# A change to a kernel

A Trainium2 kernel in raw Bass. Each change is traced through the code before it is run; then its result is given, and at the end why.

## The inputs

From the reference program:

~~~python
D_MODEL = 1024
BATCH = 1
SEQ = 256
DEPTH = 2
CHUNK = 64
Q_BLOCK = 128
RMS_EPS = 1e-6
FOX_HEADS = 4
FOX_HEAD_DIM = 64
DSA_HEADS = 4
DSA_HEAD_DIM = 64
DSA_KV_RANK = 128
IDX_HEADS = 8
IDX_HEAD_DIM = 32
IDX_TOPK = 256
RWKV_HEADS = 8
RWKV_HEAD_DIM = 64
RWKV_W_LORA = 64
RWKV_A_LORA = 64
RWKV_V_LORA = 32
RWKV_G_LORA = 128
RWKV_LN_EPS = 64e-5
FOX_W = FOX_HEADS * FOX_HEAD_DIM
DSA_W = DSA_HEADS * DSA_HEAD_DIM
RWKV_W = RWKV_HEADS * RWKV_HEAD_DIM
N_BRANCH = 3
GATE_W = N_BRANCH * D_MODEL
D_FF_DENSE = 2816
N_EXPERTS = 8
TOP_K_EXPERTS = 2
D_FF_EXPERT = 3584
FOX_COLS = (FOX_W, FOX_W, FOX_W, FOX_HEADS)
DSA_COLS = (DSA_W, DSA_KV_RANK, IDX_HEADS * IDX_HEAD_DIM, IDX_HEAD_DIM, IDX_HEADS)
RWKV_COLS = (RWKV_W, RWKV_W, RWKV_W, RWKV_W_LORA, RWKV_A_LORA, RWKV_G_LORA)
FOX_IN = sum(FOX_COLS)
DSA_IN = sum(DSA_COLS)
RWKV_IN = sum(RWKV_COLS)
D_IN = FOX_IN + DSA_IN + RWKV_IN + GATE_W
kernel_name = "hybrid_fox_dsa_rwkv7_moe_trunk"
~~~

The reference program's inputs, by name, type and shape:

~~~text
x: float32 [1, 256, 1024]
w_in: float32 [2, 1024, 6316]
b_gate: float32 [2, 3072]
g_mix: float32 [2, 1024]
fox_f_bias: float32 [2, 4]
dsa_kv_norm: float32 [2, 128]
dsa_w_uk: float32 [2, 4, 64, 128]
dsa_w_uv: float32 [2, 4, 128, 64]
rwkv_mu: float32 [2, 1792]
rwkv_w0: float32 [2, 512]
rwkv_w_up: float32 [2, 64, 512]
rwkv_a0: float32 [2, 512]
rwkv_a_up: float32 [2, 64, 512]
rwkv_g_up: float32 [2, 128, 512]
rwkv_k_k: float32 [2, 512]
rwkv_k_a: float32 [2, 512]
rwkv_r_k: float32 [2, 8, 64]
rwkv_ln_g: float32 [2, 512]
rwkv_ln_b: float32 [2, 512]
vres_down: float32 [1, 1024, 32]
vres_mu: float32 [1, 32]
vres_up: float32 [1, 32, 512]
vres_v0: float32 [1, 512]
p_fox: float32 [2, 256, 1024]
p_dsa: float32 [2, 256, 1024]
p_rwkv: float32 [2, 512, 1024]
w_out: float32 [2, 1024, 1024]
g_ffn: float32 [2, 1024]
ffn_w_gate: float32 [1, 1024, 2816]
ffn_w_up: float32 [1, 1024, 2816]
ffn_w_down: float32 [1, 2816, 1024]
router_w: float32 [1, 1024, 8]
router_b: float32 [1, 8]
moe_w_gate: float32 [1, 8, 1024, 3584]
moe_w_up: float32 [1, 8, 1024, 3584]
moe_w_down: float32 [1, 8, 3584, 1024]
g_final: float32 [1024]
~~~

## The kernel

This version passes the check below. Parts that the changes do not touch are left out, as marked.

~~~python
from contextlib import ExitStack
import concourse.bass as bass
from concourse import mybir
F32 = mybir.dt.float32
I32 = mybir.dt.int32
ALU = mybir.AluOpType
ACT = mybir.ActivationFunctionType
AX = mybir.AxisListType.X
PE_ENGINE = mybir.EngineType.PE
P = 128
D = 1024
KD = D // P
T = 256
NT = T // P
DEPTH = 2
HC = 64
NC = T // HC
NLEV = 6
EPS = 1e-6
FH, DH, RH, IH = 4, 4, 8, 8
HD = 64
TOPK = min(256, T // 4)
W_FOX = FH * HD
W_DSA = DH * HD
W_RW = RH * HD
KV = 128
# ... lines 27 to 30 left out
FF = 2816
NE = 8
FFE = 3584
NITEM = 16
LN_EPS = 64e-5
DECAY = 0.6065306597126334
NEG = -1e30
SLOT = KD * 512
CAP = 96
NG = CAP // 32
HALVES = ((0, 512), (2048, 384))
NLOAD = 24
NSMALL = 17
def trunk(nc, a, out):
    ctx = ExitStack()
    with ctx:
# ... lines 47 to 49 left out
        def place(name, shape, at=None, dt=F32):
            n = 4
            for s in shape[1:]:
                n *= s
            if at is None:
                at = cursor[0]
                cursor[0] = (at + n + 31) // 32 * 32
            assert at + n <= end, (name, at + n, end)
            return nc.alloc_sbuf_tensor_at(name, shape, dt, offset=at)
        def overlay(at, limit, items):
            made = {}
            for name, shape in items:
                n = 4
                for s in shape[1:]:
                    n *= s
                made[name] = place(name, shape, at)
                at += (n + 31) // 32 * 32
                assert at <= limit, (name, at, limit)
            return made
# ... lines 69 to 83 left out
        cst = place("cst", [P, 8])
        junk = place("junk", [P, 1])
        rs = place("rs", [P, T])
        VA = place("VA", [P, P])
        VB = place("VB", [P, 64])
# ... lines 89 to 106 left out
        NS, NSE = 3, 8
# ... lines 108 to 116 left out
        rg = r1 + 15424
# ... lines 118 to 120 left out
        AR, BK = R3["AR"], R3["BK"]
        R3 = overlay(ra + 8192, ra + 16384, [("Gv", [P, NT, W_RW]), ("yT", [P, 4, T])])
        Gv, yT = R3["Gv"], R3["yT"]
        rb = ra + 16384
# ... lines 125 to 132 left out
        rq = rb + 16384
# ... lines 134 to 138 left out
        SA = place("SA", [P, NT, W_RW], rq)
        Gs = place("Gs", [P, W_RW], rq + 8192)
        rv = rq + 16384
        R4 = overlay(rv, end, [("vf", [P, 4, T]), ("oF", [P, 2, T]), ("oD", [P, 2, T]), ("vt", [P, NT, W_RW]),
                               ("Zs", [P, 3, 4, HD]), ("zf", [P, 4, 3]), ("kinv", [P, T]), ("ginv", [P, T])])
        vf, oF, oD, vt, Zs, zf, kinv, ginv = (R4[n] for n in ("vf", "oF", "oD", "vt", "Zs", "zf", "kinv", "ginv"))
        lev128 = place("lev128", [P, NLEV, P], rv + 8192)
        tri128 = place("tri128", [P, 2, P], rv + 8192 + 3072)
        A3 = overlay(rg, rq + 16384, [("L0", [P, 4, P]), ("L1", [P, 4, T]), ("PT0", [P, 4, T]),
                                      ("PT1", [P, 4, P]), ("fq", [P, 2, T]), ("fk", [P, 2, T]),
                                      ("fv", [P, NT, W_FOX]), ("ql", [P, 4, T]), ("ol", [P, 4, T]),
                                      ("rel", [P, 2, 512]), ("dq", [P, 2, T]),
                                      ("fz", [P, T]), ("ft", [P, T]), ("F8", [P, T]),
                                      ("nF8", [P, T]), ("cc", [P, T]), ("ccs", [P, T]),
                                      ("cn", [P, T]), ("ct", [P, NT, P]), ("iq", [P, 2, T]),
                                      ("ik", [P, T]), ("iw", [P, NT, IH]),
                                      ("sc", [P, NT, T]), ("wk", [P, NT, T]), ("eq", [P, NT, T]),
                                      ("cs", [P, NT, T]), ("m8", [P, NT, 8]), ("cnt", [P, NT]),
                                      ("st", [P, 4, 4, 4]), ("crin", [P, T]), ("wrep", [P, KD, P])])
        L0, L1b, PT0, PT1, fq, fk, fv, ql, ol, rel, dq = (A3[n] for n in (
            "L0", "L1", "PT0", "PT1", "fq", "fk", "fv", "ql", "ol", "rel", "dq"))
        fz, ft, F8, nF8, cc, ccs, cn, ct, iq, ik, iw = (A3[n] for n in (
            "fz", "ft", "F8", "nF8", "cc", "ccs", "cn", "ct", "iq", "ik", "iw"))
        sc, wk, eq, cs, m8, cnt, st, crin, wrep = (A3[n] for n in (
            "sc", "wk", "eq", "cs", "m8", "cnt", "st", "crin", "wrep"))
        wf = place("wf", [P, KD, P], rg + 2048)
        nsqs = [place("nsq0", [P, KD, T], rg), place("nsq1", [P, KD, T], moe0)]
        bon = sq[:, 0:4, :]
        gg = sq[:, 4:8, :]
        xt = place("xt", [P, NT, D], r1)
        rows = place("rows", [P, 2, P], rq)
        iota_i = place("iota_i", [P, P], rv + 12288, dt=I32)
        pidx_i = place("pidx_i", [P, 1], rv + 12800, dt=I32)
        E = overlay(moe0, end, [("ht", [P, NT, D]), ("xg", [P, KD, CAP]), ("Ys", [P, NG, 256]),
# ... lines 173 to 184 left out
        F = overlay(lora0, lora1, [("gs", [P, NG, 512]), ("av", [P, NG, 512])])
        gs, av = F["gs"], F["av"]
        aT = place("aT", [P, NG, 4, P], sq0)
        banks = [ctx.enter_context(nc.psum_tensor(f"bank{i}", [P, 512], F32)) for i in range(8)]
        def sem(name):
            return ctx.enter_context(nc.semaphore(name))
        S = {n: sem(n) for n in (
# ... lines 192 to 205 left out
        def need(eng, name, value):
            assert value > 0
            eng.wait_ge(S[name], value)
        def stepper(eng, name):
            n = [0]
            def step(ins):
                ins.then_inc(S[name], 1)
                n[0] += 1
            def sync():
                if n[0]:
                    eng.wait_ge(S[name], n[0])
            return step, sync
# ... lines 218 to 220 left out
        ring = [8]
        def open_bank(pe, name, b=None):
            if b is None:
                b = turn[0] % ring[0]
                turn[0] += 1
            if fills[b]:
                pe.wait_ge(bank_done[b], fills[b])
            fills[b] += 1
            filling[name] = (b, fills[b])
            return banks[b]
        def close_bank(ins, name):
            ins.then_inc(bank_full[filling[name][0]], 1)
        def take(eng, name):
            b, n = filling[name]
            eng.wait_ge(bank_full[b], n)
            return banks[b]
        def done(ins, name):
            ins.then_inc(bank_done[filling[name][0]], 1)
        def need_sb(eng, name):
            b, n = filling[name]
            eng.wait_ge(bank_done[b], n)
        sturn = [0]
        loads = [0] * NSE
        load_at = {}
        def open_slot(pe, name):
            s = sturn[0] % NS
            sturn[0] += 1
            loads[s] += 1
            load_at[name] = (s, loads[s])
            pe.wait_ge(slot_full[s], 16 * loads[s])
            return slots[s]
        released = {}
        def free_slot(name, bank_name):
            b, n = filling[bank_name]
            released[name] = (bank_full[b], n)
        w_in = a["w_in"]
        def c3(t, k, n):
            return t[:, 0:k * n].rearrange("p (k n) -> p k n", k=k)
        def v2(bank):
            return bank[:, :].rearrange("p (m t) -> p m t", m=2)
        def v4(bank):
            return bank[:, :].rearrange("p (m t) -> p m t", m=4)
        block = ctx.enter_context(nc.Block())
        DOWN0 = FF // 512 + 1
        GI = 2
        DI = FF // 512
        loop_fill = {}
        @block.tensor
        def _(pe):
# ... lines 270 to 284 left out
            def norm(n):
                b = open_bank(pe, f"ss{n}")
                for g in range(4):
                    ins = squares(b, n, g, sq)
                close_bank(ins, f"ss{n}")
            def squares(b, n, g, src):
                need(pe, "squares", 4 * n + g + 1)
                for k in range(2 * g, 2 * g + 2):
                    ins = mm(b[:, 0:T], ones[:, :], src[:, k, :], start=k == 0, stop=k == KD - 1)
                return ins
            def first_pair(name, w, n):
                b = v2(open_bank(pe, name))
                for k in range(KD):
                    need(pe, "h_ready", KD * n + k + 1)
                    mm(b[:, 0, :], w[:, k, 0:P], h[:, k, :], start=k == 0, stop=k == KD - 1)
                ins = unit(b[:, 1, :], w, P, P)
                close_bank(ins, name)
            def unit(o, w, c, n, rhs=h, nk=KD):
                for k in range(nk):
                    ins = mm(o, w[:, k, c:c + n], rhs[:, k, :], start=k == 0, stop=k == nk - 1)
                return ins
            def pair(name, w, c, wide=P):
                b = v2(open_bank(pe, name))
                unit(b[:, 0, :], w, c, P)
                ins = unit(b[:, 1, :], w, c + P, P)
                close_bank(ins, name)
                return ins
            def tokens(o, w, c, n):
                for tt in range(NT):
                    for k in range(KD):
                        ins = mm(o[:, tt, 0:n], h[:, k, tt * P:(tt + 1) * P], w[:, k, c:c + n],
                                 start=k == 0, stop=k == KD - 1)
                return ins
            def probs_t(nm):
                need(pe, "p_ready", 2 * (2 * l + (nm == "d")) + 1)
                n = f"{l}{nm}t0"
                b = v4(open_bank(pe, n))
                for hh in range(4):
                    ins = nc.tensor.transpose(b[:, hh, :], L0[:, hh, :], ident[:, :])
                close_bank(ins, n)
                need(pe, "p_ready", 2 * (2 * l + (nm == "d")) + 2)
                for kb in range(2):
                    n = f"{l}{nm}t{1 + kb}"
                    b = v4(open_bank(pe, n))
                    for hh in range(4):
                        ins = nc.tensor.transpose(b[:, hh, :], L1b[:, hh, kb * P:(kb + 1) * P], ident[:, :])
                    close_bank(ins, n)
            for l in range(DEPTH):
                L = f"{l}"
# ... lines 334 to 356 left out
                for k in range(KD):
                    ins = mm(b[:, 0, :], wrep[:, k, :], h[:, k, :], start=k == 0, stop=k == KD - 1)
                close_bank(ins, L + "ik")
                b = open_bank(pe, L + "iw")
                bw = b[:, 0:2 * IH].rearrange("p (t e) -> p t e", t=2)
                close_bank(tokens(bw, w, 288, IH), L + "iw")
                free_slot(L + "w3", L + "iw")
                need_sb(pe, L + "iq")
                need_sb(pe, L + "ik")
                for qt in range(NT):
                    nk = P * (qt + 1)
                    rb = [open_bank(pe, f"{l}rel{qt}{r}") for r in range(4)]
                    for j in range(2):
                        for r in range(4):
                            o = 32 * r
                            ins = mm(rb[r][:, j * nk:(j + 1) * nk], iq[o:o + 32, j, qt * P:(qt + 1) * P],
                                     ik[o:o + 32, 0:nk], start=True, stop=True)
                            if j:
                                close_bank(ins, f"{l}rel{qt}{r}")
                b = open_bank(pe, L + "css")
                need(pe, "css", l + 1)
                close_bank(mm(b[:, 0:T], ones[:, :], ccs[:, :], start=True, stop=True), L + "css")
                need_sb(pe, L + "dq")
                if l == 0:
                    need(pe, "smallw_in", 16 * NSMALL)
                qb = [v2(open_bank(pe, f"{l}ql{j}")) for j in range(2)]
                for g in range(2):
                    for j in range(2):
                        ins = mm(qb[j][:, g, :], w_uk[64 * j:64 * j + 64, l, g, :], dq[64 * j:64 * j + 64, g, :],
                                 start=True, stop=True)
                        if g:
                            close_bank(ins, f"{l}ql{j}")
                w = c3(open_slot(pe, L + "w4"), KD, 512)
                pair(L + "r0", w, 0)
                pair(L + "r1", w, 256)
                free_slot(L + "w4", L + "r1")
                need_sb(pe, L + "fq")
                need_sb(pe, L + "fk")
# ... lines 395 to 434 left out
                free_slot(L + "w6", L + "v1")
                w = c3(open_slot(pe, L + "w7"), KD, 256)
                pair(L + "wg", w, 0)
                free_slot(L + "w7", L + "wg")
                if l:
                    b = open_bank(pe, L + "vl")
                    close_bank(unit(b[0:32, 0:T], v_down, 0, 32), L + "vl")
                need(pe, "cn_ready", l + 1)
                b = open_bank(pe, L + "ct")
                for j in range(NT):
                    ins = nc.tensor.transpose(b[:, j * P:(j + 1) * P], cn[:, j * P:(j + 1) * P], ident[:, :])
                close_bank(ins, L + "ct")
                need_sb(pe, L + "ql0")
                need_sb(pe, L + "ql1")
                for qt in range(NT):
                    for odd in range(2):
                        n = f"{l}dl{2 * qt + odd}"
                        b = v2(open_bank(pe, n))
                        for j in range(2):
                            ins = mm(b[:, j, 0:P * (qt + 1)], ql[:, 2 * j + odd, qt * P:(qt + 1) * P],
                                     cn[:, 0:P * (qt + 1)], start=True, stop=True)
                        close_bank(ins, n)
                probs_t("d")
                need_sb(pe, L + "ct")
                for i in range(3):
                    need_sb(pe, f"{l}dt{i}")
# ... lines 461 to 471 left out
                    p0 = 64 * (hh % 2)
                    ins = mm(b[p0:p0 + 64, hh // 2, :], w_uv[:, l, hh, :], ol[:, hh, :], start=True, stop=True)
                close_bank(ins, L + "do")
                ring[0] = 6
                half = {}
                def gate_half(u, j):
                    if u % 2 == 0 and j == 0:
                        half["w"] = c3(open_slot(pe, f"{l}g{u // 2}"), KD, 512)
                    n = f"{l}gt{u}"
                    if j == 0:
                        half["b"] = v2(open_bank(pe, n, 6 + u % 2))
                    ins = unit(half["b"][:, j, :], half["w"], 256 * (u % 2) + P * j, P)
                    if j:
                        close_bank(ins, n)
                        if u % 2:
                            free_slot(f"{l}g{u // 2}", n)
                def gate_unit(u):
                    gate_half(u, 0)
                    gate_half(u, 1)
                gate_unit(0)
                need(pe, "tanh_ready", 2 * l + 1)
                for g in range(2):
                    zb = [v2(open_bank(pe, f"{l}{nm}{g}")) for nm in ("zw", "za")]
# ... lines 495 to 545 left out
                def hs(q):
                    return slice(64 * q, 64 * q + 64)
                def head(u, j):
                    return slice((2 * j + u) * HD, (2 * j + u + 1) * HD)
                def col(u, j):
                    return slice((4 * u + j) * HD, (4 * u + j + 1) * HD)
# ... lines 552 to 572 left out
                def product(name, tt, lhs, rhs):
                    b = open_bank(pe, name)
                    for m in range(8):
                        for q in range(2):
                            ins = mm(b[hs(q), m * HC:(m + 1) * HC], lhs(q, m), rhs(q, m), start=True, stop=True)
                    close_bank(ins, name)
                for lev in range(NLEV):
# ... lines 580 to 592 left out
                            product(f"{l}Gv{tt}", tt, lambda q, m: Bm[hs(q), tt, m // 4, m % 4, 2, :],
                                    lambda q, m: vt[hs(q), tt, head(m // 4, m % 4)])
                        continue
                    gate_half(5 + lev, 0)
                    for tt in range(NT):
                        need_sb(pe, f"{l}x{lev}{tt}")
                        product(f"{l}z{lev}{tt}", tt, lambda q, m: Xs[hs(q), tt, m, :],
                                lambda q, m: Tt[hs(q), tt, m, :])
                        if lev < NLEV - 1:
                            product(f"{l}y{lev}{tt}", tt, lambda q, m: Tt[hs(q), tt, m, :],
                                    lambda q, m: Xs[hs(q), tt, m, :])
                    gate_half(5 + lev, 1)
                gate_unit(11)
                wb = c3(open_slot(pe, L + "pa"), 4, D)
                def branch(nm, src, off, nk, g, w):
                    n = f"{l}{nm}{g}"
                    b = v2(open_bank(pe, n, 6 + g % 2))
                    for j in range(2):
                        m = 2 * g + j
                        for k in range(nk):
                            ins = mm(b[:, j, :], w[:, off + k, m * P:(m + 1) * P], src[:, k, :],
                                     start=k == 0, stop=k == nk - 1)
                    close_bank(ins, n)
# ... lines 616 to 618 left out
                need_sb(pe, L + "do")
                def filler():
                    nm, src, off, g = fill.pop(0)
                    if nm == "pd" and g == 0:
                        pe.wait_ge(slot_full[load_at[L + "pa"][0]], 16 * load_at[L + "pa"][1])
                    branch(nm, src, off, 2, g, wb)
                    if not fill:
                        free_slot(L + "pa", f"{l}pd3")
                for tt in range(NT):
                    need_sb(pe, f"{l}z{NLEV - 1}{tt}")
                    need_sb(pe, f"{l}Gv{tt}")
                    need_sb(pe, f"{l}bt{tt}")
                    need_sb(pe, f"{l}kt{tt}")
# ... lines 632 to 677 left out
                for tt in range(NT):
                    for j in range(4):
                        o = (4 * tt + j) * HC
                        for u, q in quads:
                            mm(yb[q][hs(u), o:o + HC], SA[hs(q), tt, col(u, j)], Bm[hs(q), tt, u, j, 1, :],
                               start=tt == 0 and j == 0, stop=False, skip_group_check=True)
                        for u, q in quads:
                            ins = mm(yb[q][hs(u), o:o + HC], vt[hs(q), tt, head(u, j)], Bm[hs(q), tt, u, j, 3, :],
                                     start=False, stop=tt == 1 and j == 3, skip_group_check=True)
                            if tt and j == 3 and (u, q) in quads[2:]:
                                close_bank(ins, f"{l}Y{q}")
                filler()
                for nm in ("Y0", "Y1", "Yz0", "Yz1"):
                    need_sb(pe, L + nm)
                for g in range(2):
# ... lines 693 to 699 left out
                    ins = mm(b[32 * j:32 * j + 32, 0:T], hsel[:, :], ysq[:, j, :], start=True, stop=True)
                close_bank(ins, L + "gv")
                assert not fill
                need(pe, "ginv", l + 1)
                gb = [open_bank(pe, f"{l}gb{j}") for j in range(4)]
                for j in range(4):
                    r = slice(32 * j, 32 * j + 32)
                    ins = mm(gb[j][:, 0:T], lgw[r, l, :], ginv[r, :], start=True, stop=True)
                    close_bank(ins, f"{l}gb{j}")
                ring[0] = 8
                w = c3(open_slot(pe, L + "pb"), 4, D)
                for g in range(4):
                    n = f"{l}pr{g}"
# ... lines 713 to 740 left out
                if l == 0:
# ... lines 742 to 746 left out
                    def dense(i, nf, first, last):
                        sl3 = [(sturn[0] + s) % NS for s in range(3)]
                        for s, name in enumerate(("gate", "up")):
# ... lines 750 to 752 left out
                            for g in range(nf // 2):
# ... lines 754 to 756 left out
                                unit(b[:, 0, :], w, 256 * g, P)
                                unit(b[:, 1, :], w, 256 * g + P, P).then_inc(bank_full[bi], 1)
                        si = sl3[2]
                        pe.wait_ge(slot_full[si], 16 * (loads[si] + 1) + i * 16)
# ... lines 761 to 820 left out
            def gather():
                for half in range(2):
                    b = banks[half]
                    for j in range(4):
                        m = 4 * half + j
                        for tt in range(NT):
                            ins = mm(b[:, j * CAP:(j + 1) * CAP], ht[:, tt, m * P:(m + 1) * P], Sl[:, tt, :],
                                     start=tt == 0, stop=tt == NT - 1)
                    ins.then_inc(S["xg_full"], 1)
# ... lines 830 to 836 left out
                def slot(n):
                    si, r = n % NSE, n // NSE
                    pe.wait_ge(slot_full[si], i * 48 + 16 * (loads[si] + r + 1))
                    return slots[si]
# ... lines 841 to 854 left out
                def turned(half):
                    nb_ = HALVES[half][1] // P
                    for g in range(NG):
                        pe.wait_ge(S["av_done"], i * 6 + (3 + 3 * half + g + 1))
                        for b in range(nb_):
                            ins = nc.tensor.transpose(banks[3 + g][:, b * P:(b + 1) * P], av[:, g, b * P:(b + 1) * P],
                                                      ident[:, :])
                        ins.then_inc(S["t_full"], 1)
# ... lines 863 to 878 left out
                def gate_bank(g):
                    if g == 0:
                        pe.wait_ge(S["xg_done"], i * 2 + 2)
                    elif g == 2:
                        pe.wait_ge(S["x_done"], i * 4 + 1)
                def up_bank(g):
                    pe.wait_ge(S["x_done"], i * 4 + (g + 2))
                def gate_bank_again(g):
                    pe.wait_ge(S["gs_done"], i * 6 + (g + 1))
# ... lines 888 to 936 left out
        def _(sp):
            def vec(tile, row, ap):
                n = ap.shape[0]
                sp.dma_start(rows[row:row + n, tile, :], ap).then_inc(S["rows_in"], 16)
            def lk(ap):
                return ap.rearrange("l (k p) -> (l k) p", p=P)
# ... lines 943 to 958 left out
            def load(name, width, views):
                s, n = load_at[name]
                if (s, n - 1) in before:
                    sm, v = before[(s, n - 1)]
                    sp.wait_ge(sm, v)
                for i, (dst, src) in enumerate(views(slots[s])):
                    assert i == 0
                    sp.dma_start(dst, src).then_inc(slot_full[s], 16)
            before = {load_at[n]: released[n] for n in released}
            def columns(l, c0, n):
                src = w_in[l].rearrange("(k p) n -> p k n", p=P)[:, :, c0:c0 + n]
                return lambda t: [(c3(t, KD, n), src)]
# ... lines 971 to 989 left out
            for l in range(DEPTH):
                L = f"{l}"
# ... lines 992 to 1006 left out
                def branch(parts):
                    def views(t):
                        return parts(t)
                    return views
# ... lines 1011 to 1069 left out
            def first_free(n):
                if n >= NSE:
                    sp.wait_ge(S["slots_used"], n - NSE + 1)
# ... lines 1073 to 1077 left out
                def free(n):
                    sp.wait_ge(S["slots_used"], i * NLOAD + (NLOAD + n - NSE + 1))
# ... lines 1080 to 1084 left out
        def _(gp):
            count, sync = stepper(gp, "pool_step")
            def step(ins):
                count(ins)
                sync()
# ... lines 1090 to 1101 left out
            step(nc.gpsimd.memset(cst[:, 4:5], 1.0))
            nc.gpsimd.memset(cst[:, 5:6], 0.0).then_inc(S["consts"], 1)
            def masks():
                step(nc.gpsimd.memset(blk[:, :], 0.0))
# ... lines 1106 to 1136 left out
                step(nc.gpsimd.tensor_copy(level[64:128, :, :], lev128[64:128, :, 64:128]))
                nc.gpsimd.memset(cst[:, 5:6], 0.0).then_inc(S["masks"], 1)
            step(nc.gpsimd.memset(fmask[:, :, :], 0.0))
            step(nc.gpsimd.memset(dmask[:, :, :], 0.0))
            step(nc.gpsimd.memset(dmask[0:64, 0, 64:128], NEG))
            step(nc.gpsimd.memset(dmask[0:64, 1, 192:256], NEG))
            for qt in range(NT):
                o = fmask[:, qt, qt * P:(qt + 1) * P]
                step(sel(out=o, in_=o, compare_op=ALU.is_ge, fill=NEG, base=0, pattern=[[-1, P]],
                         channel_multiplier=1))
            nc.gpsimd.memset(cst[:, 5:6], 0.0).then_inc(S["amasks"], 1)
            for l in range(DEPTH):
                s_, n_ = load_at[f"{l}w1"]
# ... lines 1150 to 1154 left out
                step(nc.gpsimd.tensor_copy(wf[:, :, 0:4], src))
                nc.gpsimd.tensor_copy(wf[:, :, 64:68], src).then_inc(S["f_w"], 1)
                s_, n_ = load_at[f"{l}w3"]
                gp.wait_ge(slot_full[s_], 16 * n_)
# ... lines 1159 to 1185 left out
        def _(act):
            A = nc.scalar.activation
            step, sync = stepper(act, "scalar_step")
            need(act, "consts", 1)
            def copy(o, i, scale=1.0):
                return A(o, i, ACT.Copy, scale=scale)
            def evac(name, o, sel=lambda b: b[:, :], scale=1.0):
                b = take(act, name)
                done(copy(o, sel(b), scale), name)
            def norm_sq(n, dst, x_part):
                for g in range(4):
                    x_part(g)
                    A(dst[:, 2 * g:2 * g + 2, :], x[:, 2 * g:2 * g + 2, :], ACT.Square,
                      scale=1 / 32).then_inc(S["squares"], 1)
                step(A(junk[:, :], cst[:, 4:5], ACT.Sqrt))
            def x_first(g):
                need(act, "x_ready", 1)
            def x_dense(g):
                act.wait_ge(bank_done[4 + g], loop_fill["d"][0][4 + g] + 1)
            def norm_std(n):
                b = take(act, f"ss{n}")
                done(A(rs[:, :], b[:, 0:T], ACT.Sqrt, bias=cst[:, 1:2]), f"ss{n}")
            def exps(n, l):
                for part, buf in enumerate((L0, L1b)):
                    need(act, "max_ready", 2 * n + part + 1)
                    for hh in range(4):
                        A(buf[:, hh, :], buf[:, hh, :], ACT.Exp, bias=st[:, 2 * (n % 2) + part, 1, hh:hh + 1],
                          scale=0.125, accum_out=st[:, 2 * (n % 2) + part, 2, hh:hh + 1]
                          ).then_inc(S["exp_ready"], 1)
            for l in range(DEPTH):
                L = f"{l}"
# ... lines 1217 to 1222 left out
                if l == 0:
                    need(act, "smallw_in", 16 * NSMALL)
                done(A(fz[:, :], b[:, 0:T], ACT.Identity, bias=fbias[:, l:l + 1]), L + "ff")
                b = take(act, L + "cc")
                step(A(cc[:, :], b[:, 0:T], ACT.Copy))
                A(ccs[:, :], b[:, 0:T], ACT.Square, scale=KV ** -0.5).then_inc(S["css"], 1)
                need(act, "css", l + 1)
                done(A(ccs[0:1, 0:1], ccs[0:1, 0:1], ACT.Copy), L + "cc")
                evac(L + "dq", dq[:, :, :], v2)
                evac(L + "iq", iq[:, :, :], v2)
                evac(L + "ik", ik[:, :], lambda b: b[:, 0:T])
                evac(L + "iw", iw[:, :, :], lambda b: b[:, 0:2 * IH].rearrange("p (t e) -> p t e", t=2), 1 / 16)
                need(act, "fox_z", l + 1)
                A(ft[:, :], ft[:, :], ACT.Exp, scale=-1.0).then_inc(S["fox_e"], 1)
                need(act, "fox_e", l + 1)
                A(ft[:, :], ft[:, :], ACT.Ln, bias=cst[:, 4:5]).then_inc(S["fox_l"], 1)
                for i in range(8):
                    n = f"{l}rel{i // 4}{i % 4}"
                    b = take(act, n)
                    if 8 * l + i >= 2:
                        need(act, "rel_used", 8 * l + i - 1)
                    w = 2 * P * (i // 4 + 1)
                    done(A(rel[:, i % 2, 0:w], b[:, 0:w], ACT.Relu), n)
                b = take(act, L + "css")
                done(A(crin[:, :], b[:, 0:T], ACT.Sqrt, bias=cst[:, 1:2]), L + "css")
                evac(L + "ql0", ql[:, 0:4:2, :], v2)
                evac(L + "ql1", ql[:, 1:4:2, :], v2)
                evac(L + "r0", raw[:, 0:2, 1:], v2)
                evac(L + "r1", raw[:, 2:4, 1:], v2)
                exps(2 * l, l)
                evac(L + "k0", raw[:, 4:6, 1:], v2)
                evac(L + "k1", raw[:, 6:8, 1:], v2)
                evac(f"{l}ft0", PT0[:, :, 0:P], v4)
                evac(f"{l}ft1", PT0[:, :, P:T], v4)
                evac(f"{l}ft2", PT1[:, :, :], v4)
# ... lines 1258 to 1270 left out
                evac(L + "do", oD[:, :, :], v2)
                def gate_out(u):
                    n = f"{l}gt{u}"
                    b = v2(take(act, n))
                    for j in range(2):
                        m = 2 * u + j
                        ins = A(gates[:, m, :], b[:, j, :], ACT.Sigmoid, bias=VB[:, m + 24 * l:m + 24 * l + 1])
                        if j == 0:
                            step(ins)
                    done(ins, n)
# ... lines 1281 to 1317 left out
                for nm, o in (("bt", bt), ("kt", kt)):
                    for tt in range(NT):
                        evac(f"{l}{nm}{tt}", o[:, tt, :])
                gate_out(5)
                for tt in range(NT):
                    evac(f"{l}Gv{tt}", Gv[:, tt, :])
                for lev in range(1, NLEV):
                    for tt in range(NT):
                        evac(f"{l}x{lev}{tt}", Xs[:, tt, :, :], lambda b: b[:, :].rearrange("p (m t) -> p m t", m=8))
                    gate_out(5 + lev)
                gate_out(11)
                for c in range(NC):
                    r = slice(64 * (c % 2), 64 * (c % 2) + 64)
                    evac(f"{l}SA{c}", SA[r, c // 2, :], lambda b: b[r, :])
# ... lines 1332 to 1341 left out
                    A(ysq[:, 2 * g:2 * g + 2, :], ym[:, 2 * g:2 * g + 2, :], ACT.Square, scale=0.125).then_inc(S["gsq"], 1)
                b = take(act, L + "gv")
                done(A(ginv[:, :], b[:, 0:T], ACT.Sqrt, bias=cst[:, 3:4]), L + "gv")
                def x_out(g):
                    need_sb(act, f"{l}xo{g}")
                for g in range(4):
                    need(act, "merged", 4 * l + g + 1)
# ... lines 1349 to 1352 left out
                    def silu(i, nf):
                        for g in range(nf // 2):
                            act.wait_ge(bank_full[g], i + (fl[g] + 1))
                            act.wait_ge(bank_done[2 + g], i + fl[2 + g])
                            A(hsig[:, 2 * g:2 * g + 2, :], v2(banks[g]), ACT.Silu).then_inc(bank_done[g], 1)
# ... lines 1358 to 1369 left out
            with act.Fori(0, items) as i:
                def silu(half):
                    width = HALVES[half][1]
                    for g in range(NG):
                        if g < NG - 1:
                            act.wait_ge(S["gate_full"], i * 4 + (2 * half + g + 1))
                        else:
                            act.wait_ge(S["slots_used"], i * NLOAD + (4, 12)[half])
                        act.wait_ge(S["av_done"], i * 6 + (3 * half + g + 1))
                        A(gs[:, g, 0:width], banks[g][:, 0:width], ACT.Silu).then_inc(S["gs_done"], 1)
                def turned(half):
                    width = HALVES[half][1]
                    for g in range(NG):
                        act.wait_ge(S["t_full"], i * 6 + (3 * half + g + 1))
                        A(aT[:, g, 0:width // P, :], banks[3 + g][:, 0:width].rearrange("p (b c) -> p b c", c=P),
                          ACT.Copy).then_inc(S["aT_done"], 1)
                silu(0)
                silu(1)
                turned(0)
                turned(1)
                act.wait_ge(S["spt_full"], i * 2 + 1)
                A(SpT[:, 0:2, :], v2(banks[2]), ACT.Copy).then_inc(S["spt_done"], 1)
                act.wait_ge(S["spt_full"], i * 2 + 2)
                A(SpT[:, 2, :], banks[3][:, 0:256], ACT.Copy).then_inc(S["spt_done"], 1)
                act.wait_ge(S["d_full"], i + 1)
                A(Ys[:, 0:2, :], v2(banks[6]), ACT.Copy).then_inc(S["ys_act"], 1)
            n = 2 * DEPTH
            need(act, "x_final", 1)
            A(sq[:, :, :], x[:, :, :], ACT.Square, scale=1 / 32).then_inc(S["sq_ready"], 1)
            need(act, "y_item", 1)
            A(rs[:, :], banks[7][:, 0:T], ACT.Sqrt, bias=cst[:, 1:2]).then_inc(S["fin_ready"], 1)
            for tt in range(NT):
                need(act, "yscat", 2 * tt + 1)
                A(xt[:, tt, 0:512], banks[2 * tt][:, :], ACT.Copy).then_inc(S["out_tok"], 1)
        @block.vector
        def _(dve):
            V = nc.vector
            tt_ = V.tensor_tensor
            step, sync = stepper(dve, "vector_step")
            def col(t, c):
                return t[:, c:c + 1]
# ... lines 1411 to 1421 left out
            need(dve, "consts", 1)
            V.memset(cst[:, 6:7], 0.0).then_inc(S["x_ready"], 1)
            def norm(n, g0):
                need_sb(dve, f"ss{n}")
                step(V.reciprocal(rs[:, :], rs[:, :]))
                sync()
                for k in range(KD):
                    V.scalar_tensor_tensor(out=h[:, k, :], in0=x[:, k, :], scalar=col(VA, g0 + k), in1=rs[:, :],
                                           op0=ALU.mult, op1=ALU.mult).then_inc(S["h_ready"], 1)
# ... lines 1431 to 1450 left out
            for l in range(DEPTH):
                L = f"{l}"
# ... lines 1453 to 1487 left out
                need_sb(dve, L + "css")
                need_sb(dve, L + "cc")
# ... lines 1490 to 1557 left out
                else:
                    V.memset(cst[:, 7:8], 0.0).then_inc(S["shift_ready"], 1)
                need(dve, "shift_ready", 2 * l + 2)
                need_sb(dve, L + "v1")
# ... lines 1562 to 1582 left out
                sync()
                V.memset(cst[:, 7:8], 0.0).then_inc(S["cum_ready"], 1)
                need_sb(dve, L + "ks")
                V.reciprocal(kinv[:, :], kinv[:, :]).then_inc(S["kinv"], 1)
# ... lines 1587 to 1616 left out
                def hc(t):
                    return t.rearrange("p j (c t) -> p j c t", c=NC)
# ... lines 1619 to 1636 left out
                def m8v(b):
                    return b[:, :].rearrange("p (m t) -> p m t", m=8)
# ... lines 1639 to 1655 left out
                fillers = [("pf", g) for g in range(4)] + [("pd", g) for g in range(4)]
                def weigh():
                    nm, g = fillers.pop(0)
                    o = gates[:, (8 if nm == "pd" else 0) + 2 * g:(8 if nm == "pd" else 0) + 2 * g + 2, :]
                    b = v2(take(dve, f"{l}{nm}{g}"))
                    done(tt_(o, o, b, ALU.mult), f"{l}{nm}{g}")
                need_sb(dve, f"{l}gt11")
                for c in range(NC):
                    q = c % 2
                    r = slice(64 * q, 64 * q + 64)
# ... lines 1666 to 1691 left out
                    done(tt_(o, o, b, ALU.add), f"{l}Yz{i}")
                need_sb(dve, L + "Yz0")
                need_sb(dve, L + "Yz1")
                weigh()
                for g in range(2):
                    gsl = slice(2 * g, 2 * g + 2)
                    b = v2(take(dve, f"{l}gm{g}"))
                    done(V.scalar_tensor_tensor(out=ym[:, gsl, :], in0=b, scalar=-1.0 / HD, in1=yT[:, gsl, :],
                                                op0=ALU.mult, op1=ALU.add), f"{l}gm{g}")
                weigh()
                need_sb(dve, L + "gv")
                V.reciprocal(ginv[:, :], ginv[:, :]).then_inc(S["ginv"], 1)
# ... lines 1704 to 1720 left out
                    sync()
                    tt_(yT[:, j, :], yT[:, j, :], gg[:, j, :], ALU.mult).then_inc(S["o_ready"], 1)
                need(dve, "o_ready", 4 * l + 4)
                for g in range(4):
                    n = f"{l}pr{g}"
                    b = v2(take(dve, n))
                    o = gates[:, 16 + 2 * g:18 + 2 * g, :]
# ... lines 1728 to 1734 left out
                for g in range(4):
                    need_sb(dve, f"{l}xo{g}")
                V.memset(cst[:, 6:7], 0.0).then_inc(S["x_ready"], 1)
                norm(2 * l + 1, 16 + 8 * l)
                if l == 0:
                    fl, _, _ = loop_fill["d"]
                    def hidden(i, nf):
                        for g in range(nf // 2):
                            dve.wait_ge(bank_full[2 + g], i + (fl[2 + g] + 1))
                            dve.wait_ge(bank_done[g], i + (fl[g] + 1))
                            tt_(hid[:, 2 * g:2 * g + 2, :], hsig[:, 2 * g:2 * g + 2, :], v2(banks[2 + g]),
                                ALU.mult).then_inc(bank_done[2 + g], 1)
# ... lines 1747 to 1753 left out
                    for g in range(4):
                        dve.wait_ge(bank_done[4 + g], fl[4 + g] + 1)
                    V.memset(cst[:, 6:7], 0.0).then_inc(S["x_ready"], 1)
            b = take(dve, "rt")
            done(V.tensor_copy(lg[:, :, :], b[:, 0:2 * NE].rearrange("p (t e) -> p t e", t=2)), "rt")
# ... lines 1759 to 1835 left out
            def pick(i):
                for t in range(NT):
                    ins = V.tensor_scalar(Sl[:, t, :], iota[:, 0:CAP], posI[:, t, bass.ds(i, 1)], None, ALU.is_equal)
                return ins
            V.memset(cst[:, 6:7], 0.0).then_inc(S["av_done"], 3)
            V.memset(cst[:, 7:8], 0.0).then_inc(S["x_done"], 4)
            pick(0).then_inc(S["sel_item"], 1)
            for half in range(2):
# ... lines 1844 to 1848 left out
                def act_up(half):
                    width = HALVES[half][1]
                    for g in range(NG):
                        if g < NG - 1:
                            dve.wait_ge(S["up_full"], i * 4 + (2 * half + g + 1))
                        else:
                            dve.wait_ge(S["slots_used"], i * NLOAD + (8, 20)[half])
                        dve.wait_ge(S["gs_done"], i * 6 + (3 * half + g + 1))
                        tt_(av[:, g, 0:width], gs[:, g, 0:width], banks[3 + g][:, 0:width],
                            ALU.mult).then_inc(S["av_done"], 1)
# ... lines 1859 to 1875 left out
            dve.wait_ge(S["x_done"], items * 4 + 4)
            V.memset(cst[:, 6:7], 0.0).then_inc(S["x_final"], 1)
            need(dve, "fin_ready", 1)
            step(V.reciprocal(rs[:, :], rs[:, :]))
# ... lines 1880 to 1886 left out
_INS = ["x", "w_in", "b_gate", "g_mix", "fox_f_bias", "dsa_kv_norm", "dsa_w_uk", "dsa_w_uv", "rwkv_mu",
# ... lines 1888 to 1891 left out
def kernel(**inputs):
# ... lines 1893 to 1898 left out
    for name in _INS:
        v = _np.ascontiguousarray(inputs[name])
        arrays[f"in_{name}"] = v
        aps[name] = nc.dram_tensor(f"in_{name}", v.shape, _mybir.dt.from_np(v.dtype), kind="ExternalInput").ap()
    o = nc.dram_tensor("out_0", (1, T, D), F32, kind="ExternalOutput").ap()
# ... lines 1904 to 1907 left out
~~~

## The check

Each version is built for the chip and then run in the instruction-level simulator with its race detector on. The run must end, and the outputs must be finite and agree with the reference within bounds. A version can fail by a data race, a semaphore race, a deadlock, NaN or inf, wrong values, a read of memory that it has not written, or a refusal by the build. The simulator fills memory that was never written with NaN and refuses most reads of bytes that still belong to an earlier tile.

## Change 1, to the kernel above

~~~diff
--- before.py
+++ after.py
@@ -144,7 +144,7 @@
         vf, oF, oD, vt, Zs, zf, kinv, ginv = (R4[n] for n in ("vf", "oF", "oD", "vt", "Zs", "zf", "kinv", "ginv"))
         lev128 = place("lev128", [P, NLEV, P], rv + 8192)
         tri128 = place("tri128", [P, 2, P], rv + 8192 + 3072)
-        A3 = overlay(rg, rq + 16384, [("L0", [P, 4, P]), ("L1", [P, 4, T]), ("PT0", [P, 4, T]),
+        A3 = overlay(rg + 8192, rq + 16384, [("L0", [P, 4, P]), ("L1", [P, 4, T]), ("PT0", [P, 4, T]),
                                       ("PT1", [P, 4, P]), ("fq", [P, 2, T]), ("fk", [P, 2, T]),
                                       ("fv", [P, NT, W_FOX]), ("ql", [P, 4, T]), ("ol", [P, 4, T]),
                                       ("rel", [P, 2, 512]), ("dq", [P, 2, T]),
@@ -161,7 +161,7 @@
             "fz", "ft", "F8", "nF8", "cc", "ccs", "cn", "ct", "iq", "ik", "iw"))
         sc, wk, eq, cs, m8, cnt, st, crin, wrep = (A3[n] for n in (
             "sc", "wk", "eq", "cs", "m8", "cnt", "st", "crin", "wrep"))
-        wf = place("wf", [P, KD, P], rg + 2048)
+        wf = place("wf", [P, KD, P], rg + 10240)
         nsqs = [place("nsq0", [P, KD, T], rg), place("nsq1", [P, KD, T], moe0)]
         bon = sq[:, 0:4, :]
         gg = sq[:, 4:8, :]
@@ -361,18 +361,6 @@
                 bw = b[:, 0:2 * IH].rearrange("p (t e) -> p t e", t=2)
                 close_bank(tokens(bw, w, 288, IH), L + "iw")
                 free_slot(L + "w3", L + "iw")
-                need_sb(pe, L + "iq")
-                need_sb(pe, L + "ik")
-                for qt in range(NT):
-                    nk = P * (qt + 1)
-                    rb = [open_bank(pe, f"{l}rel{qt}{r}") for r in range(4)]
-                    for j in range(2):
-                        for r in range(4):
-                            o = 32 * r
-                            ins = mm(rb[r][:, j * nk:(j + 1) * nk], iq[o:o + 32, j, qt * P:(qt + 1) * P],
-                                     ik[o:o + 32, 0:nk], start=True, stop=True)
-                            if j:
-                                close_bank(ins, f"{l}rel{qt}{r}")
                 b = open_bank(pe, L + "css")
                 need(pe, "css", l + 1)
                 close_bank(mm(b[:, 0:T], ones[:, :], ccs[:, :], start=True, stop=True), L + "css")
@@ -386,6 +374,18 @@
                                  start=True, stop=True)
                         if g:
                             close_bank(ins, f"{l}ql{j}")
+                need_sb(pe, L + "iq")
+                need_sb(pe, L + "ik")
+                for qt in range(NT):
+                    nk = P * (qt + 1)
+                    rb = [open_bank(pe, f"{l}rel{qt}{r}") for r in range(4)]
+                    for j in range(2):
+                        for r in range(4):
+                            o = 32 * r
+                            ins = mm(rb[r][:, j * nk:(j + 1) * nk], iq[o:o + 32, j, qt * P:(qt + 1) * P],
+                                     ik[o:o + 32, 0:nk], start=True, stop=True)
+                            if j:
+                                close_bank(ins, f"{l}rel{qt}{r}")
                 w = c3(open_slot(pe, L + "w4"), KD, 512)
                 pair(L + "r0", w, 0)
                 pair(L + "r1", w, 256)
@@ -439,6 +439,22 @@
                 if l:
                     b = open_bank(pe, L + "vl")
                     close_bank(unit(b[0:32, 0:T], v_down, 0, 32), L + "vl")
+                ring[0] = 6
+                half = {}
+                def gate_half(u, j):
+                    if u % 2 == 0 and j == 0:
+                        half["w"] = c3(open_slot(pe, f"{l}g{u // 2}"), KD, 512)
+                    n = f"{l}gt{u}"
+                    if j == 0:
+                        half["b"] = v2(open_bank(pe, n, 6 + u % 2))
+                    ins = unit(half["b"][:, j, :], half["w"], 256 * (u % 2) + P * j, P)
+                    if j:
+                        close_bank(ins, n)
+                        if u % 2:
+                            free_slot(f"{l}g{u // 2}", n)
+                def gate_unit(u):
+                    gate_half(u, 0)
+                    gate_half(u, 1)
                 need(pe, "cn_ready", l + 1)
                 b = open_bank(pe, L + "ct")
                 for j in range(NT):
@@ -454,6 +470,7 @@
                             ins = mm(b[:, j, 0:P * (qt + 1)], ql[:, 2 * j + odd, qt * P:(qt + 1) * P],
                                      cn[:, 0:P * (qt + 1)], start=True, stop=True)
                         close_bank(ins, n)
+                gate_unit(0)
                 probs_t("d")
                 need_sb(pe, L + "ct")
                 for i in range(3):
@@ -472,23 +489,6 @@
                     p0 = 64 * (hh % 2)
                     ins = mm(b[p0:p0 + 64, hh // 2, :], w_uv[:, l, hh, :], ol[:, hh, :], start=True, stop=True)
                 close_bank(ins, L + "do")
-                ring[0] = 6
-                half = {}
-                def gate_half(u, j):
-                    if u % 2 == 0 and j == 0:
-                        half["w"] = c3(open_slot(pe, f"{l}g{u // 2}"), KD, 512)
-                    n = f"{l}gt{u}"
-                    if j == 0:
-                        half["b"] = v2(open_bank(pe, n, 6 + u % 2))
-                    ins = unit(half["b"][:, j, :], half["w"], 256 * (u % 2) + P * j, P)
-                    if j:
-                        close_bank(ins, n)
-                        if u % 2:
-                            free_slot(f"{l}g{u // 2}", n)
-                def gate_unit(u):
-                    gate_half(u, 0)
-                    gate_half(u, 1)
-                gate_unit(0)
                 need(pe, "tanh_ready", 2 * l + 1)
                 for g in range(2):
                     zb = [v2(open_bank(pe, f"{l}{nm}{g}")) for nm in ("zw", "za")]
@@ -593,7 +593,8 @@
                             product(f"{l}Gv{tt}", tt, lambda q, m: Bm[hs(q), tt, m // 4, m % 4, 2, :],
                                     lambda q, m: vt[hs(q), tt, head(m // 4, m % 4)])
                         continue
-                    gate_half(5 + lev, 0)
+                    if lev < NLEV - 1:
+                        gate_half(5 + lev, 0)
                     for tt in range(NT):
                         need_sb(pe, f"{l}x{lev}{tt}")
                         product(f"{l}z{lev}{tt}", tt, lambda q, m: Xs[hs(q), tt, m, :],
@@ -601,8 +602,8 @@
                         if lev < NLEV - 1:
                             product(f"{l}y{lev}{tt}", tt, lambda q, m: Tt[hs(q), tt, m, :],
                                     lambda q, m: Xs[hs(q), tt, m, :])
-                    gate_half(5 + lev, 1)
-                gate_unit(11)
+                    if lev < NLEV - 1:
+                        gate_half(5 + lev, 1)
                 wb = c3(open_slot(pe, L + "pa"), 4, D)
                 def branch(nm, src, off, nk, g, w):
                     n = f"{l}{nm}{g}"
@@ -625,6 +626,8 @@
                     if not fill:
                         free_slot(L + "pa", f"{l}pd3")
                 for tt in range(NT):
+                    if tt == 0:
+                        filler()
                     need_sb(pe, f"{l}z{NLEV - 1}{tt}")
                     need_sb(pe, f"{l}Gv{tt}")
                     need_sb(pe, f"{l}bt{tt}")
@@ -686,7 +689,7 @@
                                      start=False, stop=tt == 1 and j == 3, skip_group_check=True)
                             if tt and j == 3 and (u, q) in quads[2:]:
                                 close_bank(ins, f"{l}Y{q}")
-                filler()
+                gate_half(10, 0)
                 for nm in ("Y0", "Y1", "Yz0", "Yz1"):
                     need_sb(pe, L + nm)
                 for g in range(2):
@@ -700,12 +703,14 @@
                     ins = mm(b[32 * j:32 * j + 32, 0:T], hsel[:, :], ysq[:, j, :], start=True, stop=True)
                 close_bank(ins, L + "gv")
                 assert not fill
+                gate_half(10, 1)
                 need(pe, "ginv", l + 1)
                 gb = [open_bank(pe, f"{l}gb{j}") for j in range(4)]
                 for j in range(4):
                     r = slice(32 * j, 32 * j + 32)
                     ins = mm(gb[j][:, 0:T], lgw[r, l, :], ginv[r, :], start=True, stop=True)
                     close_bank(ins, f"{l}gb{j}")
+                gate_unit(11)
                 ring[0] = 8
                 w = c3(open_slot(pe, L + "pb"), 4, D)
                 for g in range(4):
@@ -1232,6 +1237,10 @@
                 evac(L + "iq", iq[:, :, :], v2)
                 evac(L + "ik", ik[:, :], lambda b: b[:, 0:T])
                 evac(L + "iw", iw[:, :, :], lambda b: b[:, 0:2 * IH].rearrange("p (t e) -> p t e", t=2), 1 / 16)
+                b = take(act, L + "css")
+                done(A(crin[:, :], b[:, 0:T], ACT.Sqrt, bias=cst[:, 1:2]), L + "css")
+                evac(L + "ql0", ql[:, 0:4:2, :], v2)
+                evac(L + "ql1", ql[:, 1:4:2, :], v2)
                 need(act, "fox_z", l + 1)
                 A(ft[:, :], ft[:, :], ACT.Exp, scale=-1.0).then_inc(S["fox_e"], 1)
                 need(act, "fox_e", l + 1)
@@ -1243,10 +1252,6 @@
                         need(act, "rel_used", 8 * l + i - 1)
                     w = 2 * P * (i // 4 + 1)
                     done(A(rel[:, i % 2, 0:w], b[:, 0:w], ACT.Relu), n)
-                b = take(act, L + "css")
-                done(A(crin[:, :], b[:, 0:T], ACT.Sqrt, bias=cst[:, 1:2]), L + "css")
-                evac(L + "ql0", ql[:, 0:4:2, :], v2)
-                evac(L + "ql1", ql[:, 1:4:2, :], v2)
                 evac(L + "r0", raw[:, 0:2, 1:], v2)
                 evac(L + "r1", raw[:, 2:4, 1:], v2)
                 exps(2 * l, l)
@@ -1324,8 +1329,8 @@
                 for lev in range(1, NLEV):
                     for tt in range(NT):
                         evac(f"{l}x{lev}{tt}", Xs[:, tt, :, :], lambda b: b[:, :].rearrange("p (m t) -> p m t", m=8))
-                    gate_out(5 + lev)
-                gate_out(11)
+                    if lev < NLEV - 1:
+                        gate_out(5 + lev)
                 for c in range(NC):
                     r = slice(64 * (c % 2), 64 * (c % 2) + 64)
                     evac(f"{l}SA{c}", SA[r, c // 2, :], lambda b: b[r, :])
@@ -1342,6 +1347,8 @@
                     A(ysq[:, 2 * g:2 * g + 2, :], ym[:, 2 * g:2 * g + 2, :], ACT.Square, scale=0.125).then_inc(S["gsq"], 1)
                 b = take(act, L + "gv")
                 done(A(ginv[:, :], b[:, 0:T], ACT.Sqrt, bias=cst[:, 3:4]), L + "gv")
+                gate_out(10)
+                gate_out(11)
                 def x_out(g):
                     need_sb(act, f"{l}xo{g}")
                 for g in range(4):
@@ -1659,7 +1666,8 @@
                     o = gates[:, (8 if nm == "pd" else 0) + 2 * g:(8 if nm == "pd" else 0) + 2 * g + 2, :]
                     b = v2(take(dve, f"{l}{nm}{g}"))
                     done(tt_(o, o, b, ALU.mult), f"{l}{nm}{g}")
-                need_sb(dve, f"{l}gt11")
+                need_sb(dve, f"{l}gt9")
+                weigh()
                 for c in range(NC):
                     q = c % 2
                     r = slice(64 * q, 64 * q + 64)
@@ -1692,7 +1700,6 @@
                     done(tt_(o, o, b, ALU.add), f"{l}Yz{i}")
                 need_sb(dve, L + "Yz0")
                 need_sb(dve, L + "Yz1")
-                weigh()
                 for g in range(2):
                     gsl = slice(2 * g, 2 * g + 2)
                     b = v2(take(dve, f"{l}gm{g}"))
@@ -1721,6 +1728,8 @@
                     sync()
                     tt_(yT[:, j, :], yT[:, j, :], gg[:, j, :], ALU.mult).then_inc(S["o_ready"], 1)
                 need(dve, "o_ready", 4 * l + 4)
+                need_sb(dve, f"{l}gt10")
+                need_sb(dve, f"{l}gt11")
                 for g in range(4):
                     n = f"{l}pr{g}"
                     b = v2(take(dve, n))
~~~

### Trace

1. The diff in order.
 - A3 starts at `rg + 8192`, and `wf` moves from `rg + 2048` to `rg + 10240`.
 - PE: the eight `rel` groups move behind `css`, `ql0`, `ql1`.
 - PE: `ring[0] = 6` and the gate helpers move ahead of `ct`; `gate_unit(0)` (bank 6) moves between `dl` and `probs_t("d")`.
 - PE: gate 10 leaves level 5 and gate 11 leaves the slot before `pa`; one `filler()` moves to `tt == 0`. `gate_half(10, 0)` stands where that filler was, half 1 stands before the `ginv` wait, and `gate_unit(11)` follows `gb`.
 - ACT: `css`, `ql0`, `ql1` precede the fox exponentials and `rel`; `gate_out(10)` and `gate_out(11)` follow `gv`.
 - DVE: `gt11` becomes `gt9`, one `weigh()` moves ahead of the chunk loop, and waits on `gt10`, `gt11` precede `pr`.

2. Does A3 still fit? In bytes: L0 to PT1 2048+4096+4096+2048 = 12288; fq, fk, fv give 18432; ql, ol, rel give 30720; dq 32768; the seven `[P, T]` tiles 39936; ct 40960; iq 43008; ik 44032; iw 44096; sc, wk, eq, cs 52288; m8, cnt, st 52640; crin 53664; wrep 57760. With the shift the end is `rg + 65952`. The limit is `ra + 49152`, so `ra - rg` must be at least 16800. The line that sets `ra` is left out. If the 24-row `gates` tile (24576 bytes) fills that gap, the limit is `rg + 73728` and 7776 bytes remain. The printed lines show no overflow.

3. Do aliases break? `wf` was 2048 bytes into A3 and still is: 10240 - 8192 = 2048. It shares bytes with `L1` as before, and it has left the 8192 bytes of `nsq0` at `rg`. `wrep` moves up too. Under the 24576-byte gap it spans `rq + 4512` to `rq + 8608`, touching `Gs` at `rq + 8192` by 416 bytes. `Gs` belongs to the later recurrence. The Pool's copy for layer 1 stands behind `slot_full` of `1w3`, whose load follows slot releases by PE in that layer. `rows` (`rq` to `rq + 1024`) now meets `eq`, written by DVE in the scores after the vectors were consumed. Other tiles at `rb` and `rq` are partly unseen; no printed overlap fails.

4. Can the `rel` move deadlock? PE now issues css, ql0, ql1, rel00 to rel13. ACT evacuates iw, css, ql0, ql1, then waits `fox_z`, then takes rel00 onward. The orders agree. PE's `css` needs ACT's increment, issued before `dq`; the ql matmuls need `dq`, which ACT evacuates before css. Call css bank 0: ql use 1, 2; rel0r use 3 to 6; rel10 to rel13 use 7, 0, 1, 2. Their former users iw, css, ql0, ql1 are released before ACT reaches any rel. `rel_used` thresholds are unchanged, and `smallw_in` was already required by ACT's ff evacuation. No cycle.

5. What does the earlier ring of six change? Take ct at rotation k: dl0 to dl3 take k+1 to k+4, dt0 k+5, dt1 k again, dt2 k+1. So dt1 now waits for ct's evacuation and dt2 for dl0's. If ACT took dt1 before ct this would hang. ACT's ct and dt order lies in omitted lines. PE's consumer waits name `ct` ahead of `dt0` to `dt2`, which points to ct being evacuated early, though it does not prove it. The dl0 bank is needed for the scores that precede `exps`, so it is drained before dt0 can exist.

6. Can `gate_unit(0)` stall before `probs_t("d")`? It needs bank 6 and the g0 slot. The open_slot order w7, g0 is the same. Bank 6's last occupant is from the ring of eight, issued before ct. A stall would become a hang only if that occupant were evacuated after the dt evacuations, in omitted lines. Its own output waits in bank 6 until ACT's `gate_out(0)`; no ring-six bank is 6, so nothing overwrites it.

7. Slots after the reordering: let g4 have index i. Before, g5 = i+1, pa = i+2, pb = i+3; now pa = i+1, g5 = i+2, pb = i+3. The SP order is not changed in the diff. If SP still loads g5 first, its load waits for index i-1 (g3, released by gt7), then pa waits for i-2 (g2), then pb for i (g4). All three precede PE's need. The next load waits for pa's release at pd3, and the one after for g5's at gt11; PE produces both before it needs pb. No cycle; `load_at` and `released` are built from PE's order, so destinations follow.

8. Banks 6 and 7 late in the layer: gt8 (6) and gt9 (7) are evacuated by ACT at levels 3 and 4. pf0 opens 6 and waits for gt8. Fillers alternate to pd2 (6) and pd3 (7). DVE has one weigh left after `gm`, so pd3 is the last one, issued in PE's omitted lines around gm. `gate_half(10, 0)` opens 6 after pd2's multiply; pd3 uses 7 while gate 10 is half done; `gate_half(10, 1)` finishes 6. Gate 11 opens 7 after DVE's last weigh. The start flag of half 1 clears bits, not data, over bank 6, and half 0 is already complete; the Trainium skill's PSUM page states that, so no sum is lost.

9. Do the three engines meet at `ginv`? ACT finishes gv, then waits for gt10, which PE closes before its `ginv` wait. DVE computes `ginv` after gv without waiting for a gate. PE passes, writes gb0 to gb3, then gate 11. ACT drains 11; DVE, after `o_ready`, waits for both. PE returns to a ring of eight, where pr may wait for banks 6 and 7, both released by ACT.

10. Are gate values ready for `weigh()`? pf uses rows 0 to 7 and pd rows 8 to 15, units 0 to 7, all evacuated by ACT before unit 9. The `gt9` wait covers them. Rows 20 to 23 are first read in the pr loop behind `gt10`, `gt11`. Weigh count: one removed, one added. Filler count: the same, so `assert not fill` holds. DVE's early weigh waits for pf0, which PE issues before any chunk wait.

11. Is `h` still intact for units 10 and 11? They now read it after the recurrence, beside writes of `ym` and `ysq`. The placements of `h`, `ym` and `ysq` are in omitted lines. If either tile shared `h`, values would be wrong or race. A merge result stored over `h` would stand behind DVE's `gt11` wait.

12. Weighing: every printed order closes. The riskiest new access is the late read of `h` by gates 10 and 11; its end is ordered by `need_sb(dve, f"{l}gt11")` before the merge. Open risks are an unseen alias of `h` and the unseen evacuation order of ct. The forecast is a pass.

Verdict before the run: it passes the check (chance of passing: 73 in 100).

### Result

The version failed with a data race.

~~~text
RaceCondition: Single-core race (core 0)
READ(ccs_145) without proper synchronization with prior op WRITE(ccs_145) which is Activation instruction #13, but this READ is only synchronized with Activation instructions through #12.
Prior Instruction I-5683 : ACT Activation wait:S[css]>=1 out=[dt.float32@ccs_145_set:[[256, 1], [1, 1]]] in=[dt.float32@ccs_145_set:[[256, 1], [1, 1]], 0, 1, 0] func=ActivationFunctionType.Copy  update:S[bank_done2]++1
Current Instruction I-374 :  PE Matmult wait:S[css]>=1 out=[dt.float32@bank7_set:[[512, 128], [1, 256]]] in=[dt.float32@ccs_145_set:[[256, 128], [1, 256]], dt.float32@ones_50_set:[[128, 128], [1, 128]]] start_tensor_calc=True stop_tensor_calc=True tile_size=(128, 128) tile_position=(0, 0)  update:S[bank_full7]++1
~~~

## Trying a fix

PE's `css` matmul, I-374, reads `ccs` while ACT's one-element Copy, I-5683, may still be writing it. ACT squares into `ccs` and increments `css`. It then waits `need(act, "css", l + 1)` and writes `ccs[0:1, 0:1]` over itself, incrementing `bank_done2` through `done(..., L + "cc")`. PE's `css` wait therefore covers the Square, Activation #12, but not the Copy, #13. Before the change, PE first waited for `iq` and `ik`, whose evacuations follow that Copy on ACT. Moving those waits with the `rel` block behind `css` removed that cover. PE needs the Copy's own completion, so `need_sb(pe, L + "cc")` belongs before the matmul. Restoring the `iq` and `ik` waits would also hold `css` for later evacuations. The `ql` matmuls keep `dq`; DVE waits for both `css` and `cc`.

~~~diff
--- before.py
+++ after.py
@@ -364,4 +364,5 @@
                 b = open_bank(pe, L + "css")
                 need(pe, "css", l + 1)
+                need_sb(pe, L + "cc")
                 close_bank(mm(b[:, 0:T], ones[:, :], ccs[:, :], start=True, stop=True), L + "css")
                 need_sb(pe, L + "dq")
~~~

The new wait covers Activation #13, the last printed write of `ccs` before the matmul. ACT reaches it without needing `css` from PE, so the wait closes no cycle, and it adds no count or space. The next `bank_done2` increment belongs to a later group on that bank. The remaining risk is a fault hidden until now: the late reads of `h`, the shifted A3 aliases, or the unseen evacuation order of `ct`. A pass is likelier than not. Chance of passing: 76 in 100.

The patched version passed the check.

The run confirms the wait on `cc`: the detector accepts it, and the moved blocks pass with it, though the version was not run on a chip. The patch cures the fault, because PE now waits for ACT's last write to `ccs`. It gives up only the overlap of the css matmul with that one-element Copy. The `css` wait beside it is now redundant, since the Copy itself follows `css`.

## Why change 1 failed

The rule, which the message applies: a read by one engine must be ordered after every earlier write by another engine to its bytes, by waits on the writes themselves or on something ordered after them. Before the change, PE's waits for `iq` and `ik` protected these lines, since ACT evacuates both after its second write to `ccs`.

On a chip the two accesses are unordered too, but the Copy has scale 1 and puts back the same fp32 value after the Square has finished. By the code the matmul likely reads the same number either way; not run.

The trace in hindsight. Step 4 went wrong. "PE's `css` needs ACT's increment, issued before `dq`" was used only to rule out a deadlock; that the increment covered all ACT writes to `ccs` was assumed. The printed ACT lines show a second write after it, and the diff shows the two `need_sb` lines leaving their place. Listing what those waits had ordered would have given the race. Step 12's "every printed order closes" is false for the same reason, and its riskiest new access was not the late read of `h` but the earlier read of `ccs`.

Step 4's bank numbers were relative, and they agree with the message once css is bank 7. The alias of `h` raised in step 11 is no shown fault: the patched version keeps the late gates 10 and 11 and passes.

To carry over. When a block with its waits moves behind another instruction, list every write those waits had covered for that instruction's operands, and every read they had covered of the bytes it writes, and check that a wait or an explicit drain that remains covers each of them, from the access itself or from something ordered after it, small in-place dummy writes included.
